# A change to a kernel

A Trainium2 kernel in Tile. Each change is traced through the code before it is run; then its result is given, and at the end why.

## The inputs

From the reference program:

~~~python
D_MODEL = 1024
BATCH = 1
SEQ = 256
DEPTH = 2
HEAD_DIM = 64
NA_HEADS = 8
NA_WIDTH = NA_HEADS * HEAD_DIM
GRID_W = 64
NA_KH_MAX = 8
NA_KW = 16
NA_QCOLS = 16
NA_KCOLS = NA_QCOLS + NA_KW
SW_HEADS = 8
SW_KV_HEADS = 2
SW_GROUP = SW_HEADS // SW_KV_HEADS
SW_WIDTH = SW_HEADS * HEAD_DIM
SW_KV_WIDTH = SW_KV_HEADS * HEAD_DIM
SW_WINDOW = 128
SW_BLOCK = 128
ROT_DIM = HEAD_DIM // 4
ROPE_THETA = 500000.0
OFF_QNA = NA_WIDTH
OFF_KNA = 2 * NA_WIDTH
OFF_VNA = 3 * NA_WIDTH
OFF_QSW = OFF_VNA + SW_WIDTH
OFF_KSW = OFF_QSW + SW_KV_WIDTH
OFF_VSW = OFF_KSW + SW_KV_WIDTH
N_BRANCHES = 2
PROJ_COLS = OFF_VSW + N_BRANCHES * D_MODEL
D_FF_DENSE = 2816
N_EXPERTS = 8
TOP_K = 2
D_FF_EXPERT = 3584
N_DENSE_LAYERS = (DEPTH + 1) // 2
N_MOE_LAYERS = DEPTH // 2
DEEPNORM_ALPHA = (2 * DEPTH) ** 0.25
DEEPNORM_BETA = (8 * DEPTH) ** -0.25
LN_EPS = 1e-5
NEG_INF = -1e30
kernel_name = "hybrid_natten_swa_moe_deepnorm"
~~~

The reference program's inputs, by name, type and shape:

~~~text
x: float32 [1, 256, 1024]
emb_ln_g: float32 [1024]
emb_ln_b: float32 [1024]
w_in: float32 [2, 1024, 4352]
b_gate: float32 [2, 2048]
na_rpb: float32 [2, 8, 15, 31]
sw_sink: float32 [2, 8]
w_branch_na: float32 [2, 512, 1024]
w_branch_sw: float32 [2, 512, 1024]
w_out: float32 [2, 1024, 1024]
ln1_g: float32 [2, 1024]
ln1_b: float32 [2, 1024]
ffn_w_gate: float32 [1, 1024, 2816]
ffn_w_up: float32 [1, 1024, 2816]
ffn_w_down: float32 [1, 2816, 1024]
moe_router: float32 [1, 1024, 8]
moe_w_gate: float32 [1, 8, 1024, 3584]
moe_w_up: float32 [1, 8, 1024, 3584]
moe_w_down: float32 [1, 8, 3584, 1024]
ln2_g: float32 [2, 1024]
ln2_b: float32 [2, 1024]
~~~

## The kernel

This version passes the check below.

~~~python
import math
from contextlib import ExitStack
import numpy as np
import concourse.bass as bass
import concourse.tile as tile
from concourse import mybir
from concourse.bass import ds
from concourse._compat import with_exitstack
F32 = mybir.dt.float32
F32R = mybir.dt.float32r
BF16 = mybir.dt.bfloat16
I32 = mybir.dt.int32
AF = mybir.ActivationFunctionType
OP = mybir.AluOpType
AX = mybir.AxisListType
S, D, DEPTH = 256, 1024, 2
KC = D // 128
HD = 64
NH = 8
GRID_W, NA_KW = 64, 16
PROJ = 4352
FD, FE, NE = 2816, 3584, 8
ALPHA = (2 * DEPTH) ** 0.25
EPS = 1e-5
NEG = -1e30
RPB_R, RPB_C = 15, 31
EARLY, LAST, BIAS = 8, 3, 1
SLOTS = 128
C_COS, C_SIN, C_SWM, C_NAM, C_TRI, C_IOTA, C_J, C_LOW, C_ID, C_END = np.cumsum(
    [0, 16, 16, 512, 64, 128, 128, 128, 64, 128]).tolist()
def make_consts():
    c = np.zeros((128, C_END), np.float32)
    inv = np.float32(1.0) / (np.float32(500000.0) ** (np.arange(0, 16, 2, dtype=np.float32) / np.float32(16)))
    ang = np.arange(S, dtype=np.float32)[:, None] * inv[None, :].astype(np.float32)
    c[:, C_COS:C_SIN] = np.cos(ang).reshape(2, 128, 8).transpose(1, 0, 2).reshape(128, 16)
    c[:, C_SIN:C_SWM] = np.sin(ang).reshape(2, 128, 8).transpose(1, 0, 2).reshape(128, 16)
    q = np.arange(S)[:, None]
    k = np.arange(S)[None, :]
    m = np.where(np.abs(q - k) <= 128, 0.0, NEG).astype(np.float32)
    c[:, C_SWM:C_NAM] = m.reshape(2, 128, S).transpose(1, 0, 2).reshape(128, 512)
    qc = GRID_W - 1 - np.arange(128)[:, None] % GRID_W
    kc = np.arange(GRID_W)[None, :]
    st = np.clip(qc - NA_KW // 2, 0, GRID_W - NA_KW)
    c[:, C_NAM:C_TRI] = np.where((kc >= st) & (kc < st + NA_KW), 0.0, NEG)
    p = np.arange(128)
    c[:, C_TRI:C_IOTA] = (p[:, None] < p[None, :])
    c[:, C_IOTA:C_J] = p[None, :] + 1
    c[:, C_ID:C_END] = np.eye(128)
    c[p, C_J + p + 63 - 2 * (p % 64)] = 1.0
    c[:, C_LOW:C_ID] = (np.arange(8)[None, :] < np.arange(8)[:, None]).reshape(1, 64)
    return c
@with_exitstack
def tile_encoder(ctx: ExitStack, tc: tile.TileContext, x_in, emb_g, emb_b, w_in, b_gate, na_rpb, sw_sink,
                 w_bna, w_bsw, w_out, ln1_g, ln1_b, ffn_g, ffn_u, ffn_d, router, moe_g, moe_u, moe_d,
                 ln2_g, ln2_b, pcol_in, consts_in, out):
    nc = tc.nc
    pe, act, dve, pool = nc.tensor, nc.scalar, nc.vector, nc.gpsimd
    cp = ctx.enter_context(tc.tile_pool(name="consts", bufs=1))
    wp = ctx.enter_context(tc.tile_pool(name="weights", bufs=4))
    xp = ctx.enter_context(tc.tile_pool(name="xres", bufs=1))
    bp = ctx.enter_context(tc.tile_pool(name="branches", bufs=1))
    rp = ctx.enter_context(tc.tile_pool(name="route", bufs=1))
    sp = ctx.enter_context(tc.tile_pool(name="small", bufs=4))
    pp = ctx.enter_context(tc.tile_pool(name="psum", bufs=4, space=bass.MemoryType.PSUM))
    def mm_bank():
        return pp.tile([128, 512], F32, tag="mm", name="mm")
    def acc_bank(i):
        return pp.tile([128, 512], F32, tag=f"a{i}", name=f"a{i}", bufs=1)
    flip = [0]
    def tr_bank():
        flip[0] ^= 1
        return acc_bank(2 + flip[0])
    def y_bank():
        flip[0] ^= 1
        return acc_bank(flip[0])
    xt = xp.tile([128, 2, D], F32, name="x")
    xsrc = x_in[0].rearrange("(t p) d -> p t d", p=128)
    for n in range(2):
        nc.sync.dma_start(xt[:, 0, n * 512:(n + 1) * 512], xsrc[:, 0, n * 512:(n + 1) * 512])
    pcol = cp.tile([128, 96], F32, name="pcol")
    ident = cp.tile([128, 128], F32, name="ident")
    nc.sync.dma_start(ident, consts_in[:, C_ID:C_END])
    nc.sync.dma_start(pcol, pcol_in)
    nc.sync.dma_start(xt[:, 1], xsrc[:, 1])
    cst = cp.tile([128, C_ID], F32, name="cst")
    rev = cst[:, C_J:C_LOW]
    tri = cst[:, C_TRI:C_IOTA]
    iota = cst[:, C_IOTA:C_J]
    low = cst[:, C_LOW:C_ID].rearrange("p (e f) -> p e f", e=NE)
    cos = cst[:, C_COS:C_SIN].rearrange("p (t f) -> p t f", t=2)
    sin = cst[:, C_SIN:C_SWM].rearrange("p (t f) -> p t f", t=2)
    swm = cst[:, C_SWM:C_NAM].rearrange("p (t k) -> p t k", t=2)
    nam = cst[:, C_NAM:C_TRI]
    sinks = cp.tile([128, DEPTH, NH], F32, name="sinks")
    revr = cp.tile([128, 128], F32R, name="revr")
    def late_loads():
        nc.sync.dma_start(cst, consts_in[:, :C_ID])
        nc.sync.dma_start(sinks, sw_sink.rearrange("l h -> (l h)").partition_broadcast(128))
        dve.tensor_copy(revr, rev)
    eps = cp.tile([128, 1], F32, name="eps")
    dve.memset(eps, EPS)
    hold = []
    def hold_back(n, a, v):
        hold[:] = [n, a.ins, v.ins]
    splitters = []
    extra = []
    turn = [0]
    only_extra = [None]
    def raw_tile(room=None):
        turn[0] += 1
        if room or (room is None and len(extra) > 1 and turn[0] % 8 < 4):
            return extra[0].tile([128, 2048], F32, tag="xraw", name="xraw")
        return wp.tile([128, 2048], F32, tag="raw", name="raw")
    def load_w(src, a, b):
        raw = raw_tile(only_extra[0])[:, :a * b].rearrange("p (a b) -> p a b", a=a)
        nc.sync.dma_start(raw, src)
        hi = wp.tile([128, 2048], F32R, tag="hi", name="hi")[:, :a * b].rearrange("p (a b) -> p a b", a=a)
        lo = wp.tile([128, 2048], F32R, tag="lo", name="lo")[:, :a * b].rearrange("p (a b) -> p a b", a=a)
        behind, after = hold and hold[0] <= 0, hold[1:]
        if hold:
            hold[0] -= 1
            if hold[0] < -8:
                hold.clear()
        with ExitStack() as es:
            if behind:
                es.enter_context(tc.issue_after(after[0]))
            act.activation(hi, raw, AF.Copy)
        with ExitStack() as es:
            if behind:
                es.enter_context(tc.issue_after(after[1]))
            (splitters.pop() if splitters else dve).tensor_sub(lo, raw, hi)
        return hi, lo
    def mm3(o, lh, ll, rh, rl, first, last):
        pe.matmul(o, lh, rh, start=first, stop=False)
        pe.matmul(o, lh, rl, start=False, stop=False)
        pe.matmul(o, ll, rh, start=False, stop=last)
    sq = []
    def ln_stats(v):
        st = sp.tile([128, 2, 6], F32, name="bnst")
        mv = sp.tile([128, 2], F32, name="bnmv")
        rs = sp.tile([128, 1], F32, name="bnrs")
        for i in range(2):
            dve.bn_stats(st[:, i], v[:, i * 512:(i + 1) * 512])
        dve.bn_aggr(mv, st)
        sq[:] = [act.activation(rs, mv[:, 1:2], AF.Sqrt, bias=eps)]
        dve.reciprocal(rs, rs)
        return mv[:, 0:1], rs
    def ln_norm(v):
        mean, rs = ln_stats(v)
        return sq[0], dve.tensor_scalar(v, v, mean, rs, op0=OP.subtract, op1=OP.mult)
    def bcast(v, eng=pool):
        g = xp.tile([128, D], F32, tag="gb", name="gb", bufs=1)
        eng.dma_start(g, v.partition_broadcast(128))
        return g
    def ln_apply(x, g, bsrc, eng):
        for t in range(2):
            eng.tensor_mul(x[:, t], x[:, t], g)
        b = bcast(bsrc)
        for t in range(2):
            last = eng.tensor_add(x[:, t], x[:, t], b)
        return last
    def ln_col(ln, c):
        return pcol[:, ln * 16 + c:ln * 16 + c + 1], pcol[:, ln * 16 + 8 + c:ln * 16 + 9 + c]
    def new_xT():
        return (xp.tile([128, KC, S], F32R, tag="xTh", name="xTh"),
                xp.tile([128, KC, S], F32R, tag="xTl", name="xTl"))
    def to_xT(x, ln, t, hi, lo, full=None, share=False):
        tk = slice(t * 128, (t + 1) * 128)
        for c4 in range(2):
            cs = slice(4 * c4, 4 * c4 + 4)
            ps = mm_bank().rearrange("p (c s) -> p c s", c=4)
            for i in range(4):
                c = 4 * c4 + i
                pe.transpose(ps[:, i], x[:, t, c * 128:(c + 1) * 128], ident)
            if full is not None:
                f = full[:, cs, tk]
            else:
                f = sp.tile([128, 4, 128], F32, tag="xTf", name="xTf", bufs=2)
            for i in range(4):
                g, b = ln_col(ln, 4 * c4 + i)
                if (full is not None or share) and i % 2:
                    dve.tensor_scalar(f[:, i], ps[:, i], g, b, op0=OP.mult, op1=OP.add)
                else:
                    act.activation(f[:, i], ps[:, i], AF.Identity, bias=b, scale=g)
            if full is None:
                dve.tensor_copy(hi[:, cs, tk], f)
                dve.tensor_sub(lo[:, cs, tk], f, hi[:, cs, tk])
    def finish(x, accs, t):
        for n in range(2):
            sl = x[:, t, n * 512:(n + 1) * 512]
            dve.scalar_tensor_tensor(sl, sl, ALPHA, accs[2 * t + n], op0=OP.mult, op1=OP.add)
        a, v = ln_norm(x[:, t])
        if t:
            hold_back(3, a, v)
    def mixer(l, xh, xl, rest, x, mp, close_attention, early):
        ap = open_pool("att%d" % l, 1, "right")
        win = w_in[l].rearrange("(c p) n -> p c n", p=128)
        def load_cols(c0, n):
            return [load_w(win[:, kh * 4:kh * 4 + 4, c0:c0 + n], 4, n) for kh in range(2)]
        def proj_x(ws, n, t, evict):
            ps = mm_bank()[:, :n]
            tk = slice(t * 128, (t + 1) * 128)
            for c in range(KC):
                wh, wl = ws[c // 4]
                mm3(ps, xh[:, c, tk], xl[:, c, tk], wh[:, c % 4], wl[:, c % 4], c == 0, c == 7)
            evict(t, ps)
        def proj_w(c0, evict):
            wh, wl = load_w(win[:, :, c0:c0 + 256], 8, 256)
            ps = mm_bank().rearrange("p (m s) -> p m s", m=2)
            for m in range(2):
                for c in range(KC):
                    cs = slice(m * 128, (m + 1) * 128)
                    mm3(ps[:, m], wh[:, c, cs], wl[:, c, cs], xh[:, c], xl[:, c], c == 0, c == 7)
            evict(ps)
        qksw = ap.tile([128, 2, 10, HD], F32, tag="qksw", name="qksw")
        vsw = ap.tile([128, 2, 2, HD], F32, name="vsw")
        vna = ap.tile([128, 2, NH, HD], F32, name="vna")
        qkT = ap.tile([128, 2, 4, S], F32, tag="qkT", name="qkT")
        qsT = ap.tile([128, 4, S], F32, name="qsT")
        ksT = ap.tile([128, 2, S], F32, name="ksT")
        gates = [mp.tile([128, 2, S], F32, tag="gm", name="gate", bufs=8) for _ in range(8)]
        def ev_kv(t, ps):
            act.activation(qksw[:, t, 8:10].rearrange("p h d -> p (h d)"), ps[:, :128], AF.Copy)
            act.activation(vsw[:, t].rearrange("p h d -> p (h d)"), ps[:, 128:256], AF.Copy)
        def ev_q(t, ps):
            act.activation(qksw[:, t, 0:8].rearrange("p h d -> p (h d)"), ps, AF.Copy, scale=0.125)
        def ev_vna(t, ps):
            act.activation(vna[:, t].rearrange("p h d -> p (h d)"), ps, AF.Copy)
        if l == 0:
            splitters[:] = [dve, pool]
        wkv, wq = load_cols(2048, 256), load_cols(1536, 512)
        if l == 0:
            late_loads()
        for t in range(2):
            if t:
                last = rest()
            proj_x(wkv, 256, t, ev_kv)
            proj_x(wq, 512, t, ev_q)
        wv = load_cols(1024, 512)
        for t in range(2):
            proj_x(wv, 512, t, ev_vna)
        x1, x2 = qksw[:, :, :, 0:8], qksw[:, :, :, 8:16]
        cb = cos[:, :, None, :].to_broadcast([128, 2, 10, 8])
        sb = sin[:, :, None, :].to_broadcast([128, 2, 10, 8])
        rope = ap.tile([128, 3, 2, 10, 8], F32, tag="pt", name="rope", bufs=2)
        ra, rb, rc = (rope[:, i] for i in range(3))
        dve.tensor_mul(ra, x1, cb)
        dve.tensor_mul(rb, x2, sb)
        dve.tensor_mul(rc, x1, sb)
        dve.tensor_sub(x1, ra, rb)
        dve.tensor_mul(ra, x2, cb)
        dve.tensor_add(x2, ra, rc)
        kdup = ap.tile([128, 2, 2, 2, HD], F32, tag="pt", name="kdup", bufs=2)
        for i in range(2):
            dve.tensor_copy(kdup[:, :, :, i], qksw[:, :, 8:10])
        for c2 in range(3):
            ps = tr_bank().rearrange("p (c s) -> p c s", c=2)
            for i in range(2):
                for t in range(2):
                    ts = slice(t * 128, (t + 1) * 128)
                    src = qksw[:, t, 4 * c2 + 2 * i:4 * c2 + 2 * i + 2] if c2 < 2 else kdup[:, t, i]
                    pe.transpose(ps[:, i, ts], src.rearrange("p h d -> p (h d)"), ident)
            act.activation(qsT[:, 2 * c2:2 * c2 + 2] if c2 < 2 else ksT, ps, AF.Copy)
        def scores(c, qT, kT, sc, add, sink):
            nm = sp.tile([128, 4], F32, name="nm")
            src = []
            if add is None:
                nbh = ap.tile([128, 2, 2, S], F32R, tag="qksw", name="nbh")
            pss = [mm_bank().rearrange("p (t s) -> p t s", t=2) for _ in range(2)]
            if add is None:
                for i in range(2):
                    nbl = sp.tile([128, 2, S], F32R, tag="xTf", name="nbl", bufs=2)
                    act.activation(nbh[:, i], sc[:, i], AF.Copy)
                    dve.tensor_sub(nbl, sc[:, i], nbh[:, i])
                    pe.matmul(pss[i], revr, nbh[:, i], start=True, stop=False)
                    pe.matmul(pss[i], revr, nbl, start=False, stop=False)
            for qt in range(2):
                for i in range(2):
                    pr = slice(i * 64, (i + 1) * 64)
                    pe.matmul(pss[i][:, qt], qT[pr, qt * 128:(qt + 1) * 128], kT[pr], start=add is not None,
                              stop=add is not None or qt == 1)
            for i in range(2):
                ps = pss[i]
                if add is None:
                    dve.reduce_max(nm[:, 2 * i:2 * i + 2], ps, axis=AX.X)
                    src += [ps[:, 0], ps[:, 1]]
                else:
                    dve.tensor_add(sc[:, i], ps, add)
            sc4 = sc.rearrange("p i t s -> p (i t) s")
            den = sp.tile([128, 4], F32, name="den")
            rec = sp.tile([128, 4], F32, name="rec")
            if add is not None:
                src = [sc4[:, j] for j in range(4)]
                dve.reduce_max(nm, sc4, axis=AX.X)
            if sink is not None:
                sk = sink.to_broadcast([128, 2, 2])
                dve.tensor_tensor(nm.rearrange("p (i t) -> p i t", i=2), nm.rearrange("p (i t) -> p i t", i=2), sk,
                                  op=OP.max)
            dve.tensor_scalar(nm, nm, -1.0, None, op0=OP.mult)
            for j in range(4):
                act.activation(sc4[:, j], src[j], AF.Exp, bias=nm[:, j:j + 1], accum_out=den[:, j:j + 1])
            if sink is not None:
                es = sp.tile([128, 4], F32, name="es")
                dve.tensor_tensor(es.rearrange("p (i t) -> p i t", i=2), nm.rearrange("p (i t) -> p i t", i=2), sk,
                                  op=OP.add)
                act.activation(es, es, AF.Exp)
                dve.tensor_add(den, den, es)
            dve.reciprocal(rec, den)
            dve.tensor_mul(sc4, sc4, rec[:, :, None].to_broadcast([128, 4, S]))
        def attend(sc, v, yh, yl):
            pts = []
            for i in range(2):
                ps = tr_bank().rearrange("p (k s) -> p k s", k=2)
                for kc in range(2):
                    for qt in range(2):
                        pe.transpose(ps[:, kc, qt * 128:(qt + 1) * 128], sc[:, i, qt, kc * 128:(kc + 1) * 128], ident)
                pt = ap.tile([128, 2, S], F32, tag="pt", name="pt", bufs=2)
                act.activation(pt, ps, AF.Copy)
                pts.append(pt)
            def out():
                yb = y_bank()[:, :S]
                for kc in range(2):
                    for i in range(2):
                        pe.matmul(yb[i * 64:(i + 1) * 64], v(kc, i), pts[i][:, kc], start=kc == 0, stop=kc == 1)
                act.activation(yh, yb, AF.Copy)
                dve.tensor_sub(yl, yb, yh)
            return out
        sw = bp.tile([128, 2, 4, S], F32R, tag="br0", name="sw")
        na = bp.tile([128, 2, 4, S], F32R, tag="br1", name="na")
        swh, swl, nah, nal = sw[:, 0], sw[:, 1], na[:, 0], na[:, 1]
        def sw_scores(c):
            sc = ap.tile([128, 2, 2, S], F32, tag="sc", name="sc", bufs=3)
            scores(c, qsT[:, c], ksT[:, c // 2], sc, swm, sinks[:, l, 2 * c:2 * c + 2, None])
            return lambda: attend(sc, lambda kc, i: vsw[:, kc, c // 2], swh[:, c], swl[:, c])
        def na_bias(c):
            sc = ap.tile([128, 2, 2, S], F32, tag="sc", name="nb", bufs=3)
            for qt in range(2):
                for r in range(2):
                    for i in range(2):
                        off = ((l * NH + 2 * c + i) * RPB_R + 7 - 2 * qt - r) * RPB_C + 15 - 63
                        src = bass.AP(tensor=na_rpb.tensor, offset=na_rpb.offset + off,
                                      ap=[[1, 64], [RPB_C, 4], [1, 64]])
                        pool.dma_start(sc[r * 64:(r + 1) * 64, i, qt].rearrange("p (k c) -> p k c", k=4), src)
            v = sc.rearrange("p i t (k c) -> p (i t k) c", k=4)
            pool.tensor_add(v, v, nam[:, None, :].to_broadcast([128, 16, 64]))
            return sc
        def na_scores(c, sc):
            scores(c, qkT[:, 0, c], qkT[:, 1, c], sc, None, None)
            return lambda: attend(sc, lambda kc, i: vna[:, kc, 2 * c + i], nah[:, c], nal[:, c])
        def ev_qk(c):
            return lambda ps: act.activation(qkT[:, c // 2, 2 * (c % 2):2 * (c % 2) + 2], ps, AF.Copy,
                                             scale=0.125 if c < 2 else 1.0)
        def ev_gate(j):
            def ev(ps):
                for m in range(2):
                    b, g = divmod(2 * j + m, 8)
                    act.activation(gates[g][:, b], ps[:, m], AF.Identity,
                                   bias=pcol[:, 64 + l * 16 + 2 * j + m:65 + l * 16 + 2 * j + m])
            return ev
        turned, out, nbs = None, None, {}
        for u in range(12):
            proj_w(u * 256 if u < 4 else 2304 + (u - 4) * 256, ev_qk(u) if u < 4 else ev_gate(u - 4))
            if out:
                out()
            scored = sw_scores(u) if u < 4 else na_scores(u - 4, nbs.pop(u - 4)) if u < 8 else None
            out = turned and turned()
            turned = scored
            if BIAS <= u < BIAS + 4:
                with tc.issue_after(last.ins):
                    nbs[u - BIAS] = na_bias(u - BIAS)
        close_attention(ap)
        for g in gates:
            act.activation(g, g, AF.Sigmoid)
        merged = []
        for n in range(2):
            ws = [load_w(wb[l].rearrange("(c p) n -> p c n", p=128)[:, :, n * 512:(n + 1) * 512], 4, 512)
                  for wb in (w_bna, w_bsw)]
            for mi in range(4):
                m = n * 4 + mi
                cs = slice(mi * 128, (mi + 1) * 128)
                ps = mm_bank().rearrange("p (b s) -> p b s", b=2)
                for b, (yh, yl) in enumerate(((nah, nal), (swh, swl))):
                    wh, wl = ws[b]
                    for c in range(4):
                        mm3(ps[:, b], wh[:, c, cs], wl[:, c, cs], yh[:, c], yl[:, c], c == 0, c == 3)
                tm = sp.tile([128, 2, S], F32, tag="xTf", name="tm", bufs=2)
                dve.tensor_mul(tm, ps, gates[m])
                dve.tensor_add(tm[:, 0], tm[:, 0], tm[:, 1])
                mg = mp.tile([128, 2, S], F32R, tag="gm", name="merged", bufs=8)
                act.activation(mg[:, 0], tm[:, 0], AF.Copy)
                dve.tensor_sub(mg[:, 1], tm[:, 0], mg[:, 0])
                merged.append(mg)
        wo = w_out[l].rearrange("(c p) n -> p c n", p=128)
        wos = [[load_w(wo[:, kh * 4:kh * 4 + 4, n * 512:(n + 1) * 512], 4, 512) for kh in range(2)] for n in range(2)]
        accs = [acc_bank(i) for i in range(4)]
        for t in range(2):
            tk = slice(t * 128, (t + 1) * 128)
            for n in range(2):
                for c in range(KC):
                    if t and 8 * n + c >= EARLY and (8 * n + c - EARLY) % 2 == 0:
                        next(early, None)
                    wh, wl = wos[n][c // 4]
                    mm3(accs[2 * t + n], merged[c][:, 0, tk], merged[c][:, 1, tk], wh[:, c % 4], wl[:, c % 4], c == 0, c == 7)
            finish(x, accs, t)
    pools = {}
    def open_pool(name, bufs, side):
        es = ExitStack()
        p = es.enter_context(tc.tile_pool(name=name, bufs=bufs, side=side, reuse_waits="tile"))
        pools[name] = es
        return p
    def dense_ffn(x, xh, xl, rest, fp, early):
        wg = ffn_g[0].rearrange("(c p) n -> p c n", p=128)
        wu = ffn_u[0].rearrange("(c p) n -> p c n", p=128)
        wd = ffn_d[0].rearrange("(c p) n -> p c n", p=128)
        accs = [acc_bank(i) for i in range(4)]
        NJ = FD // 256
        def load_gu(j):
            return [load_w(w[:, :, j * 256:(j + 1) * 256], 8, 256) for w in (wg, wu)]
        def new_h():
            return (fp.tile([128, 2, S], F32R, name="hh", bufs=4), fp.tile([128, 2, S], F32R, name="hl", bufs=4))
        def first():
            ws = load_gu(0)
            hh, hl = new_h()
            hts = []
            for t in range(2):
                if t:
                    yield
                tk = slice(t * 128, (t + 1) * 128)
                ps = mm_bank().rearrange("p (b s) -> p b s", b=2)
                for b, (wh, wl) in enumerate(ws):
                    for c in range(KC):
                        mm3(ps[:, b], xh[:, c, tk], xl[:, c, tk], wh[:, c], wl[:, c], c == 0, c == 7)
                h = fp.tile([128, S], F32, name="h", bufs=3)
                act.activation(h, ps[:, 0], AF.Silu)
                dve.tensor_mul(h, h, ps[:, 1])
                hts.append(h)
            yield hh, hl
            for t, h in enumerate(hts):
                tk = slice(t * 128, (t + 1) * 128)
                ps = mm_bank().rearrange("p (m s) -> p m s", m=4)[:, 0:2]
                for m in range(2):
                    pe.transpose(ps[:, m], h[:, m * 128:(m + 1) * 128], ident)
                act.activation(hh[:, :, tk], ps, AF.Copy)
                dve.tensor_sub(hl[:, :, tk], ps, hh[:, :, tk])
            yield
        def gate_up(j):
            ws = load_gu(j)
            hh, hl = new_h()
            for m in range(2):
                cs = slice(m * 128, (m + 1) * 128)
                ps = mm_bank().rearrange("p (b s) -> p b s", b=2)
                for b, (wh, wl) in enumerate(ws):
                    for c in range(KC):
                        mm3(ps[:, b], wh[:, c, cs], wl[:, c, cs], xh[:, c], xl[:, c], c == 0, c == 7)
                h = fp.tile([128, S], F32, name="h", bufs=3)
                act.activation(h, ps[:, 0], AF.Silu)
                dve.tensor_mul(h, h, ps[:, 1])
                act.activation(hh[:, m], h, AF.Copy)
                dve.tensor_sub(hl[:, m], h, hh[:, m])
            return hh, hl
        def load_d(j):
            return load_w(wd[:, 2 * j:2 * j + 2], 2, 1024)
        def down(j, t, h, d):
            tk = slice(t * 128, (t + 1) * 128)
            (hh, hl), (dh, dl) = h, d
            for n in range(2):
                ns = slice(n * 512, (n + 1) * 512)
                for m in range(2):
                    mm3(accs[2 * t + n], hh[:, m, tk], hl[:, m, tk], dh[:, m, ns], dl[:, m, ns],
                        j == 0 and m == 0, j == NJ - 1 and m == 1)
        steps = first()
        next(steps)
        rest()
        hs = [next(steps)]
        for j in range(1, NJ):
            hs.append(gate_up(j))
            if j == 1:
                next(steps)
            if j <= NJ - LAST:
                d = load_d(j - 1)
                for t in range(2):
                    down(j - 1, t, hs[j - 1], d)
        ds_ = [load_d(j) for j in range(NJ - LAST, NJ)]
        for t in range(2):
            for j in range(NJ - LAST, NJ):
                if t and j == NJ - 1:
                    next(early)
                down(j, t, hs[j], ds_[j - NJ + LAST])
            finish(x, accs, t)
    nxt = []
    def early(ln):
        nxt[:] = new_xT()
        yield to_xT(xt, ln, 0, *nxt, share=ln == 0)
    def rest(ln, g, b):
        def part():
            to_xT(xt, ln, 1, *xT)
            return ln_apply(xt, emb if ln == 0 else bcast(g), b, pool)
        return part
    first = ln_norm(xt[:, 0])
    with tc.issue_after(first[1].ins):
        second = ln_norm(xt[:, 1])
    next(early(0))
    xT = list(nxt)
    with tc.issue_after(second[0].ins):
        emb = bcast(emb_g, act)
    with tc.tile_pool(name="mix0", bufs=1) as mp:
        mixer(0, *xT, rest(0, emb_g, emb_b), xt, mp, lambda ap: pools["att0"].close(), early(1))
    xT = list(nxt)
    with tc.tile_pool(name="ffn0", bufs=1) as fp:
        dense_ffn(xt, *xT, rest(1, ln1_g[0], ln1_b[0]), fp, early(2))
    xT = list(nxt)
    rt = {}
    def prefetch_room(ap):
        pools["att1"].close()
        extra.append(open_pool("wextra", 4, "right"))
        ctx.push(pools["wextra"])
        rt["wr"] = wr = xp.tile([128, KC, 32], F32, tag="gb", name="wr", bufs=1)
        pool.memset(wr, 0.0)
        pool.dma_start(wr[:, :, 0:NE], router[0].rearrange("(c p) e -> p c e", p=128))
    ones = rp.tile([128, 128], BF16, name="ones")
    pool.memset(ones, 1.0)
    trib = rp.tile([128, 128], BF16, name="trib")
    pool.tensor_copy(trib, tri)
    lg = rp.tile([128, 2, NE], F32, name="lg")
    rank = rp.tile([128, 2, NE], F32, name="rank")
    Ab = rp.tile([128, 2, NE], BF16, name="Ab")
    A = rp.tile([128, 2, NE], F32, name="A")
    pos = rp.tile([128, 2, NE], F32, name="pos")
    cnt_f = rp.tile([128, NE], F32, name="cnt_f")
    def route(t):
        tk = slice(t * 128, (t + 1) * 128)
        if not t:
            rt["xth"] = bp.tile([128, 2, D], F32R, tag="br0", name="xth")
            rt["xtl"] = bp.tile([128, 2, D], F32R, tag="br1", name="xtl")
            rt["xfull"] = xp.tile([128, KC, S], F32, tag="xTh", name="xfull")
        xth, xtl, xfull = rt["xth"], rt["xtl"], rt["xfull"]
        to_xT(xt, 3, t, None, None, full=xfull)
        act.activation(xth[:, t], xt[:, t], AF.Copy)
        (dve if t else pool).tensor_sub(xtl[:, t], xt[:, t], xth[:, t])
        yield
        ps = mm_bank()
        for c in range(KC):
            r = slice(32 * (c % 4), 32 * (c % 4) + 32)
            pe.matmul(ps[r, :128], rt["wr"][:, c], xfull[:, c, tk], start=c < 4, stop=c >= 4)
        lgT = sp.tile([128, 128], F32, tag="xTf", name="lgT", bufs=2)
        dve.tensor_copy(lgT, ps[:, :128])
        yield
        ps = mm_bank()[:, :128]
        pe.transpose(ps, lgT, ident)
        dve.tensor_reduce(lg[:, t], ps.rearrange("p (g e) -> p e g", g=4)[:, 0:NE], axis=AX.X, op=OP.add)
        gt = sp.tile([128, NE, NE], F32, tag="xTf", name="gt", bufs=2)
        eq = rp.tile([128, NE, NE], F32, name="eq")
        this = lg[:, t, :, None].to_broadcast([128, NE, NE])
        other = lg[:, t, None, :].to_broadcast([128, NE, NE])
        dve.tensor_tensor(eq, other, this, op=OP.is_equal)
        dve.tensor_tensor(gt, other, this, op=OP.is_gt)
        dve.tensor_tensor(eq, eq, low, op=OP.mult)
        dve.tensor_add(gt, gt, eq)
        dve.tensor_reduce(rank[:, t], gt, axis=AX.X, op=OP.add)
        dve.tensor_scalar(Ab[:, t], rank[:, t], 1.5, None, op0=OP.is_lt)
        dve.tensor_scalar(A[:, t], rank[:, t], 1.5, None, op0=OP.is_lt)
        yield
        ps = mm_bank()
        if t:
            pe.matmul(ps[:, 0:8], ones, Ab[:, 0], start=True, stop=False)
        pe.matmul(ps[:, 0:8], trib, Ab[:, t], start=not t, stop=True)
        if t:
            pe.matmul(ps[:, 8:16], ones, Ab[:, 0], start=True, stop=False)
            pe.matmul(ps[:, 8:16], ones, Ab[:, 1], start=False, stop=True)
        dve.scalar_tensor_tensor(pos[:, t], ps[:, :8], 1.0, A[:, t], op0=OP.add, op1=OP.mult)
        if t:
            act.activation(cnt_f, ps[:, 8:16], AF.Copy)
        yield
    with tc.tile_pool(name="mix1", bufs=1, reuse_waits="tile") as mp:
        mixer(1, *xT, rest(2, ln2_g[0], ln2_b[0]), xt, mp, prefetch_room, route(0))
    ep = ctx.enter_context(tc.tile_pool(name="moe", bufs=1, reuse_waits="tile"))
    xth, xtl = rt["xth"], rt["xtl"]
    hold_act = []
    def route_weights():
        oh = [ep.tile([128, 2, NE], F32, name=f"oh{i}") for i in range(2)]
        v = [ep.tile([128, 2], F32, name=f"v{i}") for i in range(2)]
        tmp = ep.tile([128, 2, NE], F32, name="rt_tmp")
        for i in range(2):
            dve.tensor_scalar(oh[i], rank, float(i), None, op0=OP.is_equal)
            dve.tensor_mul(tmp, oh[i], lg)
            dve.reduce_sum(v[i], tmp, axis=AX.X)
        w1 = ep.tile([128, 2], F32, name="w1")
        e2 = v[1]
        dve.tensor_sub(e2, v[1], v[0])
        with tc.issue_after(hold_act[-1].ins):
            act.activation(e2, e2, AF.Exp)
        dve.tensor_scalar(w1, e2, 1.0, None, op0=OP.add)
        dve.reciprocal(w1, w1)
        dve.tensor_mul(e2, e2, w1)
        comb = ep.tile([128, 2, NE], F32, name="comb")
        dve.tensor_mul(comb, oh[0], w1[:, :, None].to_broadcast([128, 2, NE]))
        dve.tensor_mul(tmp, oh[1], e2[:, :, None].to_broadcast([128, 2, NE]))
        dve.tensor_add(comb, comb, tmp)
        cmax = ep.tile([128, 1], F32, name="cmax")
        dve.reduce_max(cmax, cnt_f, axis=AX.X)
        cmi = ep.tile([128, 1], I32, name="cmi")
        dve.tensor_copy(cmi, cmax)
        return comb, cmi
    def gather(S_sel, n, bank=lambda c2: mm_bank()):
        gh = xp.tile([128, KC, 256], F32R, tag="xTh", name="geh")[:, :, :n]
        gl = xp.tile([128, KC, 256], F32R, tag="xTl", name="gel")[:, :, :n]
        pss = {}
        def token_tile(c2, t):
            if not t:
                pss[c2] = bank(c2).rearrange("p (c s) -> p c s", c=2)[:, :, :n]
            for i in range(2):
                c = 2 * c2 + i
                for k, src in enumerate((xth, xtl)):
                    pe.matmul(pss[c2][:, i], src[:, t, c * 128:(c + 1) * 128], S_sel[:, t], start=i + k + t == 0,
                              stop=i + k + t == 3)
        def out(c2):
            cs = slice(2 * c2, 2 * c2 + 2)
            f = sp.tile([128, 2, S], F32, tag="xTf", name="gef", bufs=2)[:, :, :n]
            for i in range(2):
                g, b = ln_col(3, 2 * c2 + i)
                a = act.activation(f[:, i], pss[c2][:, i], AF.Identity, bias=b, scale=g)
            dve.tensor_copy(gh[:, cs], f)
            dve.tensor_sub(gl[:, cs], f, gh[:, cs])
            return a
        def step(c2):
            for t in range(2):
                token_tile(c2, t)
            return out(c2)
        return gh, gl, [lambda c2=c2: step(c2) for c2 in range(KC // 2)], (token_tile, out)
    def select(S_sel, sl, pcols, base, ts=(0, 1)):
        for t in ts:
            if base:
                dve.tensor_scalar(S_sel[:, t, sl], iota, float(base), pcols(t), op0=OP.add, op1=OP.is_equal)
            else:
                dve.tensor_scalar(S_sel[:, t, sl], iota, pcols(t), None, op0=OP.is_equal)
    NJ = FE // 512
    def expert_start(S_sel):
        ST = ep.tile([128, S], F32R, name="ST", bufs=2)
        ps = tr_bank()
        for t in range(2):
            pe.transpose(ps[:, t * 128:(t + 1) * 128], S_sel[:, t].bitcast(F32), ident)
        dve.tensor_copy(ST, ps[:, :S])
        return ST
    def gate_up(wg, wu, gh, gl, j):
        pss = []
        for w in (wg, wu):
            ps = mm_bank()
            for kh in range(2):
                wh, wl = load_w(w[:, kh * 4:kh * 4 + 4, j * 512:(j + 1) * 512], 4, 512)
                for k in range(4):
                    c = kh * 4 + k
                    mm3(ps, gh[:, c], gl[:, c], wh[:, k], wl[:, k], c == 0, c == 7)
            pss.append(ps)
        h = ep.tile([128, 512], F32, name="eh", bufs=2)
        act.activation(h, pss[0], AF.Silu)
        dve.tensor_mul(h, h, pss[1])
        return h
    def h_split(h):
        ps = tr_bank()
        for m in range(4):
            pe.transpose(ps[:, m * 128:(m + 1) * 128], h[:, m * 128:(m + 1) * 128], ident)
        hh = ep.tile([128, 512], F32R, tag="ehh", name="ehh", bufs=2)
        hl = ep.tile([128, 512], F32R, tag="ehl", name="ehl", bufs=2)
        act.activation(hh, ps, AF.Copy)
        dve.tensor_sub(hl, ps, hh)
        return hh, hl
    def down(wd, hh, hl, yb, j, between=()):
        between = list(between)
        for dhf in range(2):
            dh, dl = load_w(wd[:, 4 * j + 2 * dhf:4 * j + 2 * dhf + 2], 2, 1024)
            for k in range(2):
                m = 2 * dhf + k
                ms = slice(m * 128, (m + 1) * 128)
                for n in range(2):
                    ns = slice(n * 512, (n + 1) * 512)
                    mm3(yb[n], hh[:, ms], hl[:, ms], dh[:, k, ns], dl[:, k, ns],
                        j == 0 and m == 0, j == NJ - 1 and m == 3)
                if between:
                    between.pop(0)()
    def expert_out(yb):
        yh = ep.tile([128, 2, 512], F32R, name="yeh")
        yl = xp.tile([128, 2, 512], F32R, tag="gb", name="yel", bufs=1)
        for n in range(2):
            act.activation(yh[:, n], yb[n], AF.Copy)
            dve.tensor_sub(yl[:, n], yb[n], yh[:, n])
        return yh, yl
    def expert_end(ST, ys, ccols):
        for t in range(2):
            tk = slice(t * 128, (t + 1) * 128)
            for n in range(2):
                ns = slice(n * 512, (n + 1) * 512)
                ps = mm_bank()
                pe.matmul(ps, ST[:, tk], ys[0][:, n], start=True, stop=False)
                pe.matmul(ps, ST[:, tk], ys[1][:, n], start=False, stop=True)
                dve.scalar_tensor_tensor(xt[:, t, ns], ps, ccols(t), xt[:, t, ns], op0=OP.mult, op1=OP.add)
    mgv = moe_g[0].rearrange("e (c p) n -> p e c n", p=128)
    muv = moe_u[0].rearrange("e (c p) n -> p e c n", p=128)
    mdv = moe_d[0].rearrange("e (c p) n -> p e c n", p=128)
    def pair_select(Sp, pi, ts=(0, 1)):
        for i in range(2):
            e = 2 * pi + i
            select(Sp, slice(i * 128, (i + 1) * 128), lambda t: pos[:, t, e:e + 1], 0, ts)
    def pair_start(pi):
        Sp = ep.tile([128, 2, 256], F32R, name="Sp", bufs=2)
        pair_select(Sp, pi)
        gh, gl, steps, _ = gather(Sp, 256)
        return Sp, (gh, gl), steps
    extra.append(True)
    turn[0] = -1
    splitters[:] = [pool, pool, pool, dve]
    Sp = ep.tile([128, 2, 256], F32R, name="Sp", bufs=2)
    pair_select(Sp, 0, (0,))
    gh, gl, _, (gather_tile, gather_out) = gather(Sp, 256, acc_bank)
    for c2 in range(KC // 2):
        gather_tile(c2, 0)
    for _ in route(1):
        pass
    pair_select(Sp, 0, (1,))
    for c2 in range(KC // 2):
        gather_tile(c2, 1)
        hold_act[:] = [gather_out(c2)]
    pair = Sp, (gh, gl), None
    hold.clear()
    comb, cmi = route_weights()
    ln_apply(xt, bcast(ln1_g[1]), ln1_b[1], pool)
    for t in range(2):
        pool.tensor_scalar(xt[:, t], xt[:, t], ALPHA, None, op0=OP.mult)
    late = None
    ends = []
    for e in range(NE):
        Sp, (gh, gl), _ = pair
        hs = slice(e % 2 * 128, e % 2 * 128 + 128)
        for j in range(NJ):
            h = gate_up(mgv[:, e], muv[:, e], gh[:, :, hs], gl[:, :, hs], j)
            steps = []
            if j == NJ - 1 and e % 2 and e + 1 < NE:
                pair = pair_start(e // 2 + 1)
                steps = pair[2]
            if late:
                late(steps)
            if j == 1 and ends:
                ends.pop()()
            if j == 0:
                ST = expert_start(Sp[:, :, hs])
                yb = [acc_bank(n) for n in range(2)]
            def late(between, e=e, j=j, h=h, ST=ST, yb=yb):
                hh, hl = h_split(h)
                down(mdv[:, e], hh, hl, yb, j, between)
                if j == NJ - 1:
                    ys = expert_out(yb)
                    ends.append(lambda: expert_end(ST, ys, lambda t: comb[:, t, e:e + 1]))
    late([])
    ends.pop()()
    gbf = raw_tile(False)
    gf, bf = gbf[:, :D], gbf[:, D:]
    pool.dma_start(gf, ln2_g[1].partition_broadcast(128))
    pool.dma_start(bf, ln2_b[1].partition_broadcast(128))
    cnt = nc.values_load(cmi[0:1, 0:1], min_val=0, max_val=S)
    with tc.If(cnt > SLOTS):
        only_extra[0] = True
        with tc.For_i(0, NE, 1) as e:
            pe_col = ep.tile([128, 2, 1], F32, name="pe_col")
            ce_col = ep.tile([128, 2, 1], F32, name="ce_col")
            dve.tensor_copy(pe_col, pos[:, :, ds(e, 1)])
            dve.tensor_copy(ce_col, comb[:, :, ds(e, 1)])
            Sp = ep.tile([128, 2, 256], F32R, name="Sp", bufs=2)
            select(Sp, slice(0, 128), lambda t: pe_col[:, t], SLOTS)
            gh, gl, steps, _ = gather(Sp[:, :, 0:128], 128)
            for step in steps:
                step()
            wg, wu, wd = (w[:, ds(e, 1)].rearrange("p e c n -> p (e c) n") for w in (mgv, muv, mdv))
            ST = expert_start(Sp[:, :, 0:128])
            yb = [acc_bank(n) for n in range(2)]
            for j in range(NJ):
                hh, hl = h_split(gate_up(wg, wu, gh, gl, j))
                down(wd, hh, hl, yb, j)
            expert_end(ST, expert_out(yb), lambda t: ce_col[:, t])
    ov = out[0].rearrange("(t p) d -> p t d", p=128)
    for t in range(2):
        mean, rs = ln_stats(xt[:, t])
        for n in range(2):
            ns = slice(n * 512, (n + 1) * 512)
            v = xt[:, t, ns]
            dve.scalar_tensor_tensor(v, v, mean, gf[:, ns], op0=OP.subtract, op1=OP.mult)
            dve.scalar_tensor_tensor(v, v, rs, bf[:, ns], op0=OP.mult, op1=OP.add)
            nc.sync.dma_start(ov[:, t, ns], v)
_INS = ["x", "emb_ln_g", "emb_ln_b", "w_in", "b_gate", "na_rpb", "sw_sink", "w_branch_na", "w_branch_sw", "w_out",
        "ln1_g", "ln1_b", "ffn_w_gate", "ffn_w_up", "ffn_w_down", "moe_router", "moe_w_gate", "moe_w_up",
        "moe_w_down", "ln2_g", "ln2_b"]
_OUTS = [((1, S, D), "float32")]
def kernel(**inputs):
    import numpy as _np
    import concourse.bacc as _bacc
    import concourse.tile as _tile
    from concourse import mybir as _mybir
    from concourse.bass_utils import run_bass_kernel_spmd as _run
    nc = _bacc.Bacc("TRN2", target_bir_lowering=False, num_devices=1)
    arrays, args = {}, []
    cols = [inputs["emb_ln_g"], inputs["emb_ln_b"]]
    for w, l in (("ln1", 0), ("ln2", 0), ("ln1", 1)):
        cols += [inputs[w + "_g"][l], inputs[w + "_b"][l]]
    cols += [v for v in inputs["b_gate"]]
    laid = {"consts": make_consts(),
            "pcol": _np.ascontiguousarray(_np.concatenate([_np.asarray(v).reshape(-1, 128) for v in cols]).T)}
    for name in _INS + ["pcol", "consts"]:
        a = laid[name] if name in laid else _np.ascontiguousarray(inputs[name])
        arrays[f"in_{name}_dram"] = a
        args.append(nc.dram_tensor(f"in_{name}_dram", a.shape, _mybir.dt.from_np(a.dtype), kind="ExternalInput").ap())
    for i, (shape, dtype) in enumerate(_OUTS):
        dt = _mybir.dt.from_np(_np.dtype(dtype))
        args.append(nc.dram_tensor(f"out_{i}_dram", shape, dt, kind="ExternalOutput").ap())
    with _tile.TileContext(nc) as tc:
        tile_encoder(tc, *args)
    r = _run(nc, [arrays], core_ids=[0])
    return r.results[0]["out_0_dram"]
~~~

## The check

Each version is built for the chip and then run in the instruction-level simulator with its race detector on. The run must end, and the outputs must be finite and agree with the reference within bounds. A version can fail by a data race, a semaphore race, a deadlock, NaN or inf, wrong values, a read of memory that it has not written, or a refusal by the build. The simulator fills memory that was never written with NaN and refuses most reads of bytes that still belong to an earlier tile. Tile gives a tile its slot at its first write; tiles of one tag take their slots in the order in which the code first writes them, while other ready work may be reordered; a deadlock over slots is found when the kernel is built. The race detector takes semaphore waits and drains, with what follows from them, as order. Queue order serves between TensorE's matmuls and transposes, except in the row-tile case below; on another engine it does not order a compute instruction's write after an earlier compute instruction's read, whatever the distance. It also counts as data races, when nothing orders them, two engines on one PSUM bank and 32-partition quadrant, reads included; two matmuls from different row tiles of one tiling mode into one bank and quadrant; and two Pool instructions in which different Q7 cores both read or both write the same 16 partitions, the cores being counted from each operand's start partition. A wait on an engine's compute instruction covers its earlier compute instructions. Most reads of SBUF or PSUM bytes last written under another tensor's name are refused, padding included.

## Change 1, to the kernel above

~~~diff
--- before.py
+++ after.py
@@ -24,7 +24,7 @@
 EPS = 1e-5
 NEG = -1e30
 RPB_R, RPB_C = 15, 31
-EARLY, LAST, BIAS = 8, 3, 1
+EARLY, LAST, BIAS = 8, 3, 0
 SLOTS = 128
 C_COS, C_SIN, C_SWM, C_NAM, C_TRI, C_IOTA, C_J, C_LOW, C_ID, C_END = np.cumsum(
     [0, 16, 16, 512, 64, 128, 128, 128, 64, 128]).tolist()
@@ -340,7 +340,7 @@
                         off = ((l * NH + 2 * c + i) * RPB_R + 7 - 2 * qt - r) * RPB_C + 15 - 63
                         src = bass.AP(tensor=na_rpb.tensor, offset=na_rpb.offset + off,
                                       ap=[[1, 64], [RPB_C, 4], [1, 64]])
-                        pool.dma_start(sc[r * 64:(r + 1) * 64, i, qt].rearrange("p (k c) -> p k c", k=4), src)
+                        act.dma_start(sc[r * 64:(r + 1) * 64, i, qt].rearrange("p (k c) -> p k c", k=4), src)
             v = sc.rearrange("p i t (k c) -> p (i t k) c", k=4)
             pool.tensor_add(v, v, nam[:, None, :].to_broadcast([128, 16, 64]))
             return sc
@@ -366,8 +366,7 @@
             out = turned and turned()
             turned = scored
             if BIAS <= u < BIAS + 4:
-                with tc.issue_after(last.ins):
-                    nbs[u - BIAS] = na_bias(u - BIAS)
+                nbs[u - BIAS] = na_bias(u - BIAS)
         close_attention(ap)
         for g in gates:
             act.activation(g, g, AF.Sigmoid)
~~~

### Trace

1. The diff, in order.
 - Hunk 1: `BIAS` goes from 1 to 0, so `na_bias(0..3)` runs at u = 0..3 instead of 1..4. This touches pool `att0`/`att1`, tag `sc`, bufs=3.
 - Hunk 2: the bias loads move from the `pool` to the `act` queue. Destination is still `sc[r*64:(r+1)*64, i, qt]`, source is still the `na_rpb` access pattern.
 - Hunk 3: `tc.issue_after(last.ins)` around `na_bias` goes. `last` is still assigned but no longer used.

2. Legality of hunk 2. The source and destination are both F32 with no cast, accumulate or transpose. The Trainium skill's DMA page permits a plain copy from ACT (HWDGE). Each copy has 64 × 4 runs, far below 65,535 descriptors per engine. The partition is stepped by dim 0 only (`[1, 64]` against 64 partitions). The offset is unchanged: for l=0, c=0, i=0, qt=1, r=1 it is 4·31 − 48 = 76, as before. Nothing illegal here.

3. Does the Pool add read bytes before they land? `pool.tensor_add(v, v, nam...)` reads the tile the DMAs wrote, and Tile tracks that dependence across engines. `nam` is a slice of `cst`, written by `late_loads()`, which for l=0 precedes the u loop. Closed.

4. Does the removed `issue_after` carry data? `last` is the final add of `ln_apply` on `xt`, while `na_bias` touches `sc`, `na_rpb` and `nam`. No shared bytes, so only an issue-order hint is lost.

5. Slots of tag `sc` before the change. First writes come in the order sw0, sw1, nb0, sw2, nb1, sw3, nb2, nb3. A sw tile is freed by its transposes in `attend`, called through `turned()` one trip later. An nb tile is passed to `na_scores` and overwritten by `act.activation(sc4[:, j], ...)`. It is freed only by the transposes of its own `attend`: na0 is scored at u=4 and attended at u=5. When sw3 needs a slot, the holders are nb0, nb1, sw2. sw2 is freed by its own transposes, which do not need sw3. nb2 then takes sw3's slot after its transposes, and nb3 takes nb0's after na0's. Every need is met.

6. The same count with `BIAS = 0`, where `na_bias(u)` follows `turned()` in each trip.
 - u=0: sw0, nb0 are written. Holders: sw0, nb0.
 - u=1: sw1 is written; sw0 is attended and freed; nb1 takes its slot. Holders: nb0, sw1, nb1.
 - u=2: sw2 waits for sw1's transposes, which come later in the code but need nothing of sw2, so they can run ahead. Holders: nb0, nb1, sw2. nb2 then needs a slot, which sw2's transposes at u=3 supply.
 - u=3: the code writes sw3 after nb2, and both have tag `sc`. Holders at sw3's first write: nb0, nb1, nb2. All three slots hold bias tiles.

7. Can one of nb0..nb2 be freed without sw3? nb0 needs `na_scores(0, ...)` at u=4 and its attend at u=5. Question: can that work run past the blocked sw3? In `scores`, sw3's first write is `dve.tensor_add(sc[:, i], ps, add)`, and its `nm` is first written by `dve.reduce_max(nm, sc4, ...)`, which needs that add. na0's `nm` shares the tag and is first written later in code, at `dve.reduce_max(nm[:, 2*i:2*i+2], ps, ...)`. Tiles of one tag are first written in code order, so na0's `nm` must follow sw3's. `den` and `rec` bind the same way. na0's exponentials read `nm`, and its transposes read those exponentials.

8. A second path says the same. `attend` for sw3 at u=4 first writes banks from `tr_bank()` (tags a2/a3, bufs=1) and `pt` tiles; na0's attend at u=5 uses the same tags after it. Even with `nm` out of the picture, nb0's release stands behind sw3's transposes.

9. Could nb2 let sw3 go first? No: the tag rule fixes nb2 before sw3. It does not stay blocked either, since sw2's transposes free it a slot. Could the `mm` banks matter? sw3 holds two of four, which only adds pressure. The queue moved to ACT does not alter the slot count.

10. Weighing. Cycle: sw3's slot needs nb0 (or nb1, nb2) released; that needs na0's softmax and transposes; those need sw3's `nm` and transpose banks first written; those need sw3's slot. It holds on every schedule and already arises for l=0. The forecast is that the build finds a slot deadlock in tag `sc` before anything is simulated. Hunks 2 and 3 bring no earlier fault.

Verdict before the run: it deadlocks (chance of passing: 4 in 100).

### Result

The version deadlocked.

~~~text
DeadlockException: Deadlock detected!
Tile gb_2071 (needed by I-2072, InstDMACopy from kernel.py::153) is waiting for a slot of tag 'gb' (without tag= or offset=, a tile's tag is its name) of pool 'xres' (bufs=1); all of that tag's slots are held by gb_2067.
Tile sc_783 (needed by I-791, InstTensorTensor from kernel.py::288) is waiting for a slot of tag 'sc' (without tag= or offset=, a tile's tag is its name) of pool 'att0' (bufs=3); all of that tag's slots are held by nb_493, nb_598, nb_710.
Tile mm_945 (needed by I-946, InstMatmult from kernel.py::134) is waiting for a slot of tag 'mm' (without tag= or offset=, a tile's tag is its name) of pool 'psum' (bufs=4); all of that tag's slots are held by mm_785, mm_786, mm_898, mm_899.
Tile nbh_1111 (needed by I-1115, InstActivation from kernel.py::273) is waiting for a slot of tag 'qksw' of pool 'att0' (bufs=1); all of that tag's slots are held by nbh_1004.
Tile hi_1340 (needed by I-1342, InstActivation from kernel.py::127) is waiting for a slot of tag 'hi' (without tag= or offset=, a tile's tag is its name) of pool 'weights' (bufs=4); all of that tag's slots are held by hi_1048, hi_1155, hi_1262, hi_941.
Tile raw_1531 (needed by I-1532, InstDMACopy from kernel.py::116) is waiting for a slot of tag 'raw' (without tag= or offset=, a tile's tag is its name) of pool 'weights' (bufs=4); all of that tag's slots are held by raw_1338, raw_1402, raw_1459, raw_1525.
If the tiles on a line above must be live at the same time, raise bufs= for their tag or give some of them another tag.
  line 811, in kernel: with _tile.TileContext(nc) as tc:
~~~

## Trying a fix

Step 6 found this, and step 7 the cycle: `sc_783` is sw3, and `nb_493`, `nb_598`, `nb_710` are nb0 to nb2. `BIAS = 0` set it off. A repair can free one `sc` slot; a fourth will not fit SBUF, while `gb`, also 4 KiB, is idle during these trips.

~~~diff
--- before.py
+++ after.py
@@ -334,5 +334,8 @@
             return lambda: attend(sc, lambda kc, i: vsw[:, kc, c // 2], swh[:, c], swl[:, c])
         def na_bias(c):
-            sc = ap.tile([128, 2, 2, S], F32, tag="sc", name="nb", bufs=3)
+            if c == 2:
+                sc = xp.tile([128, 2, 2, S], F32, tag="gb", name="nb", bufs=1)
+            else:
+                sc = ap.tile([128, 2, 2, S], F32, tag="sc", name="nb", bufs=3)
             for qt in range(2):
                 for r in range(2):
~~~

With nb2 in `gb`, sw3 meets nb0, nb1 and sw2, and sw2's transposes free its slot; nb3 then follows sw3's. The `gb` slot is freed by `ln_apply` beforehand and is next wanted after attention, by the feed-forward part or by `wr`. SBUF does not grow. The remaining risk is an ordering fault from the ACT loads or the missing `issue_after` that the deadlock hid; Tile's tracked dependences should cover both. Chance of passing: 88 in 100.

The patched version passed the check.

The run confirms that moving only nb2 out of `sc` clears the slot cycle, and that the ACT loads without `issue_after` pass with it, though neither was tested alone; the patched version was not run on a chip. The patch cures the fault. It gives up some freedom: nb2's loads wait for `ln_apply`'s last use of `gb`, and the slot's next tile waits for na2's transposes.

## Why change 1 failed

The rule that decides the case is in the check's text: tiles of one tag are first written in the order of the code. It fixes nb2 before sw3 in `sc` and sw3's `nm` before na0's. That the wait runs through `nm` is likely, since no line names it.

In the passing kernel, `BIAS` = 1 put nb2 after sw3, so sw3 found sw2's slot, whose release does not need sw3.

On a chip. The build stops while the instructions are being ordered, so no program exists and nothing reaches a chip.

The trace in hindsight. Steps 6 and 7 decided it, and both hold: step 6 ends with three bias tiles in the `sc` slots, which the message confirms, and step 7 closes the cycle through `nm`, a link that the message does not print. Recounted and correct: the offset 4·31 − 48 = 76, the order for `BIAS` = 1 in step 5, and the trips in step 6. The ACT loads and the removed `issue_after` of steps 2 to 4 were not simulated in the failing version; the patched version ran with both and passed, which agrees with those steps. No step rested on left-out lines.

To carry over. When a prefetch that shares a tag with other tiles is moved earlier, list the tag's first writes in code order and count the holders at each one. If all slots hold tiles whose consumers must follow the waiting tile, also through the first-write order of other tags such as `nm`, the build deadlocks.
